# A change to a kernel

A Trainium2 kernel in raw Bass. Each change is traced through the code before it is run; then its result is given, and at the end why.

## The inputs

From the reference program:

~~~python
D_MODEL = 2048
BATCH = 1
SEQ = 256
DEPTH = 2
N_MIXERS = 3
EPS = 1e-6
Q_BLOCK = 128
MLSTM_HEADS = 8
MLSTM_DV = D_MODEL // MLSTM_HEADS
MLSTM_DQK = MLSTM_DV // 2
MLSTM_CHUNK = 128
MLSTM_CONV = 3
MLSTM_QK_CH = 2 * MLSTM_HEADS * MLSTM_DQK
MLSTM_COLS = MLSTM_QK_CH + 2 * MLSTM_HEADS * MLSTM_DV + 4 * MLSTM_HEADS
MLA_HEADS = D_MODEL // 128
MLA_NOPE = 128
MLA_ROPE = 64
MLA_DV = 128
MLA_KV_RANK = 512
ROPE_BASE = 10000.0
MLA_COLS = MLA_HEADS * (MLA_NOPE + MLA_ROPE) + MLA_KV_RANK + MLA_ROPE
DIL_GROUPS = ((128, 1), (512, 4), (2048, 16))
DIL_HEADS = D_MODEL // 256
DIL_DH = 128
DIL_COLS = len(DIL_GROUPS) * 3 * DIL_HEADS * DIL_DH
N_EXPERTS = 16
N_GROUPS = 4
EXPERTS_PER_GROUP = N_EXPERTS // N_GROUPS
TOP_K = 2
D_EXPERT = D_MODEL // 4
kernel_name = "hybrid_mlstm_mla_dilated_moe_encoder"
~~~

The reference program's inputs, by name, type and shape:

~~~text
x: float32 [1, 256, 2048]
norm_mix: float32 [2, 2048]
norm_ffn: float32 [2, 2048]
a_w_in: float32 [1, 2048, 6176]
a_conv_w: float32 [1, 3, 2048]
a_gate_b: float32 [1, 32]
a_out_norm: float32 [1, 2048]
a_w_out: float32 [1, 2048, 2048]
b_w_in: float32 [1, 2048, 3648]
b_kv_norm: float32 [1, 512]
b_w_ukv: float32 [1, 512, 4096]
b_q_norm: float32 [1, 192]
b_k_norm: float32 [1, 192]
b_w_out: float32 [1, 2048, 2048]
c_w_in: float32 [0, 2048, 9216]
c_q_norm: float32 [0, 3, 128]
c_k_norm: float32 [0, 3, 128]
c_w_out: float32 [0, 1024, 2048]
router_w: float32 [2048, 16]
router_b: float32 [16]
moe_w_gate: float32 [2, 16, 2048, 512]
moe_w_up: float32 [2, 16, 2048, 512]
moe_w_down: float32 [2, 16, 512, 2048]
~~~

## The kernel

This version passes the check below. Parts that the changes do not touch are left out, as marked.

~~~python
import concourse.bass as bass
from concourse import mybir
from contextlib import ExitStack
P = 128
D = 2048
SEQ = 256
NT = SEQ // P
DC = D // P
EPS = 1e-6
UNIT_K = 4
UNIT_C = 512
RING = 8
# ... lines 13 to 33 left out
SLOTS = 64
EXTRA = SEQ // SLOTS - 1
OVER_PAIRS = EXTRA * (N_EXP // 2)
PAIR_UNITS = 24
LAYER_PAIRS = PAIRS + OVER_PAIRS
LAYER_GATHERS = LAYER_PAIRS + 1
MIDDLE = PAIRS - 2
C_ID = 0
C_TRI = 128
C_ONE = 256
C_IOTA = 384
C_MASK = 640
C_LT = 896
C_COS = 912
C_SIN = C_COS + 2 * ROPE
C_SUM = C_SIN + 2 * ROPE
C_ALL = C_SUM + 16
MASKED = 1e30
TINY = 1.1754944e-38
V_FFN = 0
V_CONV = 32
V_KV = 80
V_ROWS = 84
V_OUT = 84
V_MIX = 100
V_ALL = 132
U_QK = 0
U_V = U_QK + 16
U_O = U_V + 16
U_AOUT = U_O + 16
U_MOE0 = U_AOUT + 16
WIDE = 2 * RING + 2
ONCE = 2
EARLY = WIDE + ONCE
HALVES = 4
U_CKV = U_MOE0 + PAIRS * PAIR_UNITS
U_PAIRS = U_CKV + 4
U_BOUT = U_PAIRS + 5 * (HEADS_B // 2)
U_MOE1 = U_BOUT + 16
PAIR_Q = 2 * DQ_B
U_ALL = U_MOE1 + PAIRS * PAIR_UNITS
FINE = 56
SINGLES = ({6, 7, 10, 11, *range(EARLY, FINE)}, {6, 7, 10, 11, 12, 13, 14, 15, *range(EARLY, FINE)})
def in_turn(k):
    return k // 4 * 4 + (0, 2, 1, 3)[k % 4]
def before_in_slot(k):
    return k - EARLY if k < 2 * WIDE else k - WIDE
def expert(u):
    return U_MOE0 <= u < U_CKV or u >= U_MOE1
def split(u):
    k, singles = (u - U_MOE0, SINGLES[0]) if u < U_CKV else (u - U_MOE1, SINGLES[1])
    return expert(u) and (k in singles or k >= PAIRS * PAIR_UNITS - HALVES)
def places():
    slots, turns, held = [], [], [0] * EARLY
    def seat(k):
        return k if k < WIDE - ONCE else k + ONCE if k < WIDE else (k - ONCE) % WIDE
    for u in range(U_ALL):
        if u < U_MOE0:
            s = u % RING
        elif u < U_CKV:
            s = seat(u - U_MOE0)
        elif u < U_MOE1:
            s = (u - U_CKV) % RING
        else:
            k = seat(u - U_MOE1)
            s = (k + U_MOE1 - U_CKV) % RING if k < RING else k
        if not expert(u) or s % 2 == 0 or split(u):
            held[s] += 1
        slots.append(s)
        turns.append(held[s])
    return slots, turns
PLACE, TURN = places()
def last_in(s):
    return max(k for k in range(PAIRS * PAIR_UNITS) if PLACE[U_MOE0 + k] == s)
S_CKV = U_MOE0
S_PAIRS = S_CKV + 4
S_BOUT = S_PAIRS + 5 * (HEADS_B // 2)
S_ALL = S_BOUT + 16
ROW = 40
NORMS = ("n0", "n2")
# ... lines 114 to 119 stand in the diff
OVER_DVE = (("sel_ready", OVER_PAIRS + 1), ("xg_ready", 4 * OVER_PAIRS + 4), ("a_ready", 2 * OVER_PAIRS),
            ("sct_ready", OVER_PAIRS), ("x_added", 8 * OVER_PAIRS), ("y_low", 4 * OVER_PAIRS))
def pair_turn(l, i):
    return LAYER_PAIRS * l + i + (OVER_PAIRS if i >= MIDDLE else 0)
def gather_turn(l, i):
    return LAYER_GATHERS * l + i + (OVER_PAIRS + 1 if i >= MIDDLE else 0)
OUT_BANKS = (((6, 7), (0, 1), (2, 3), (0, 1)), ((6, 7), (4, 5), (1, 3), (0, 2)))
HEAD_ORDER = ((0, 0), (0, 1), (0, 2), (1, 0), (1, 1), (1, 2), (0, 3), (1, 3),
              (2, 0), (2, 1), (2, 2), (2, 3), (3, 0), (3, 1), (3, 2), (3, 3))
OUT_ORDER = ((0, 0), (0, 1), (0, 2), (1, 0), (1, 1), (1, 2), (2, 0), (2, 1),
             (0, 3), (1, 3), (2, 2), (2, 3), (3, 0), (3, 1), (3, 2), (3, 3))
N_PAIR = HEADS_B // 2
FIRST_BANKS = (0, 1, 4, 5, 6, 7, 4, 5)
class Chain:
    def __init__(self, eng, sem, base=0):
        self.eng, self.sem, self.base, self.n = eng, sem, base, 0
    def __call__(self, ins):
        self.n += 1
        ins.then_inc(self.sem, 1)
        self.eng.wait_ge(self.sem, self.base + self.n)
def trunk(nc, w, out):
    f32 = mybir.dt.float32
    i32 = mybir.dt.int32
    ALU = mybir.AluOpType
    ACT = mybir.ActivationFunctionType
    AX = mybir.AxisListType
    ds = bass.ds
    ctx = ExitStack()
    with ctx:
        def sb(name, shape, dt=f32):
            return ctx.enter_context(nc.sbuf_tensor(name, shape, dt))
        sems = {}
        def sem(name):
            if name not in sems:
                sems[name] = ctx.enter_context(nc.semaphore(name))
            return sems[name]
        f32r = mybir.dt.float32r
        start = (nc.sbuf_base + 127) // 128 * 128
        top = [start]
        def at(name, offset, shape, dt=f32):
            return nc.alloc_sbuf_tensor_at(name, shape, dt, offset=offset)
        def sb(name, shape, dt=f32):
            n = 4
            for d in shape[1:]:
                n *= d
            offset, top[0] = top[0], top[0] + (n + 31) // 32 * 32
            assert top[0] <= nc.sbuf_usable_end, (name, top[0])
            return at(name, offset, shape, dt)
        X = sb("X", [P, NT, D])
        XN = sb("XN", [P, NT, D])
        XTH = sb("XTH", [P, DC, SEQ], f32r)
        over_at = top[0]
        XTL = sb("XTL", [P, DC, SEQ], f32r)
        HI = [sb(f"HI{s}", [P, UNIT_K, UNIT_C], f32r) for s in range(2)]
        OV = [at(f"OV{s}", over_at + s * UNIT_K * UNIT_C * 4, [P, UNIT_K, UNIT_C]) for s in range(4)]
        OVER_DOUBLE = [at(f"OVD{s}", over_at + 2 * s * UNIT_K * UNIT_C * 4, [P, 2, UNIT_K, UNIT_C]) for s in range(2)]
        WIDE_DOUBLE = at("WIDED", over_at - 2 * UNIT_K * UNIT_C * 4, [P, 2, UNIT_K, UNIT_C])
        DOUBLE = {}
        ring, LO = [], []
        for s in range(RING):
            here = top[0]
            if s % 2 == 0:
                DOUBLE[s] = at(f"DOUBLE{s}", here, [P, 2, UNIT_K, UNIT_C])
            ring.append(sb(f"ring{s}", [P, UNIT_K, UNIT_C]))
            LO.append(at(f"LO{s}", here, [P, UNIT_K, UNIT_C], f32r))
        DOUBLE[RING + 2], DOUBLE[RING + 4], DOUBLE[RING + 6] = OVER_DOUBLE[1], WIDE_DOUBLE, OVER_DOUBLE[0]
        DOUBLE[RING + 8] = sb("SPARE", [P, 2, UNIT_K, UNIT_C])
        CON = sb("CON", [P, C_ALL])
        VEC = sb("VEC", [P, V_ALL])
        RW = sb("RW", [P, DC, N_EXP])
        VFF = sb("VFF", [P, 2, DC])
        RB = sb("RB", [P, N_EXP])
        SSQ = sb("SSQ", [P, 8])
        FLAG = sb("FLAG", [P, 2], i32)
        SM = sb("SM", [P, 2, 8])
        SMA = sb("SMA", [P, 2, NT * HEADS_A])
        MPB = sb("MPB", [P, NT])
        RSB = sb("RSB", [P, SEQ])
        GBC = sb("GBC", [P, 2])
        RST = sb("RST", [P, NT])
        SSB = sb("SSB", [P, NT, D // UNIT_C])
        TRI_R, ONE_R = (sb(f"{n}_R", [P, P], f32r) for n in ("TRI", "ONE"))
        PS = ctx.enter_context(nc.psum_tensor("PS", [P, 8, 512], f32))
# ... lines 203 to 300 left out
        def ps4(bank):
            return PS[:, bank, :].rearrange("p (a b) -> p a b", a=4)
# ... lines 303 to 331 left out
        def _(sp):
            used = sem("unit_used")
            def unit(u, src, i=0):
                if U_CKV <= u < U_CKV + RING:
                    sp.wait_ge(used, U_MOE0 + in_turn(last_in(PLACE[u])) + 1)
                elif u >= RING:
# ... lines 338 to 456 left out
            for i in range(HEADS_B // 2):
                for n in range(4):
                    unit(U_PAIRS + 5 * i + n, b_in[n][:, :, i * PAIR_Q:(i + 1) * PAIR_Q])
                if i == 0:
                    sp.wait_ge(sem("x_final"), 8)
# ... lines 462 to 470 left out
            for d in range(3):
                sp.wait_ge(sem("x_final"), 8 + 2 * d + 2)
                cols = slice(UNIT_C * d, UNIT_C * (d + 1))
                sp.dma_start(rows[:, :, cols], X[:, :, cols]).then_inc(sem("stored"), 16)
            for t in range(NT):
                sp.wait_ge(sem("x_final"), 8 + 6 + t + 1)
# ... lines 477 to 524 left out
        def _(pe):
            used = sem("unit_used")
            def turn_tokens(v, g, t, bank):
                for k in range(4):
                    c = 4 * g + k
                    last = pe.transpose(PS[:, bank, k * P:(k + 1) * P], v[:, t, c * P:(c + 1) * P], IDENT)
# ... lines 531 to 713 left out
                last.then_inc(sem("inter_done"), 1)
                pe.wait_ge(sem("dt_ready"), h + 1)
                if h % 2 == 0 and h:
                    for t in range(NT):
                        pe.wait_ge(sem("xn_ready"), h - 1 + t)
                        turn_tokens(XN, h // 2 - 1, t, 1 - t)
                for j in range(4):
                    d, c = divmod(j, 2)
                    if j >= 2:
                        pe.wait_ge(sem("intra_ready"), 4 * h + j - 1)
                    pe.matmul(PS[:, (5, 2)[j % 2], 0:DV_A + 1], a_["DT"][:, d, c * P:(c + 1) * P],
                              VA[:, c, h, 0:DV_A + 1], start=True, stop=True).then_inc(sem("intra_done"), 1)
            def head_unit(k):
                b, n = HEAD_ORDER[k]
                token_unit(U_AOUT + k, OUT_BANKS[0][b], HTP, UNIT_K * n, n == 0, n == 3, k == 15, chunks("h", n))
            turn, logits, logit_sums = router_side(0, "aout_free", 0)
            pe.wait_ge(sem("router_loaded"), 32)
            pe.wait_ge(sem("o_free"), 2 + HEADS_A)
            for k in range(3):
                head_unit(k)
            pe.wait_ge(sem("intra_ready"), 4 * HEADS_A)
            pe.wait_ge(sem("inter_read"), HEADS_A)
            for t in range(NT):
                pe.wait_ge(sem("xn_ready"), 7 + t)
                turn_tokens(XN, 3, t, 2 + t)
            for k in range(3, 8):
                head_unit(k)
            turn(0)
            pe.wait_ge(sem("xt_tmp"), 8)
            head_unit(8)
            logits(0)
            turn(1)
            head_unit(9)
            logits(1)
            head_unit(10)
            head_unit(11)
            pe.wait_ge(sem("aout_free"), 4)
            head_unit(12)
            turn(2)
            head_unit(13)
            logits(2)
            head_unit(14)
            head_unit(15)
            turn(3)
            logits(3)
            logit_sums()
            def keep_on(bank, *columns):
                for n in columns:
                    pe.matmul(PS[:, bank, 0:n], ONES, X[:, 0, 0:n], start=True, stop=True)
            def route(l):
                keep_on(0, 512, 512, 512)
                pe.wait_ge(sem("mask_ready"), l + 1)
                pe.matmul(PS[:, 1, 0:N_EXP], TRI_R[:, :], MK[:, 0, :], start=True, stop=True)
                pe.matmul(PS[:, 1, N_EXP:2 * N_EXP], ONE_R[:, :], MK[:, 0, :], start=True, stop=False)
                pe.matmul(PS[:, 1, N_EXP:2 * N_EXP], TRI_R[:, :], MK[:, 1, :], start=False, stop=True)\
                    .then_inc(sem("positions"), 1)
                pe.matmul(PS[:, 5, 0:N_EXP], ONE_R[:, :], MK[:, 0, :], start=True, stop=False)
                pe.matmul(PS[:, 5, 0:N_EXP], ONE_R[:, :], MK[:, 1, :], start=False, stop=True)\
                    .then_inc(sem("counts"), 1)
            def turn_final(g):
                for t in range(NT):
                    pe.wait_ge(sem("x_final"), 2 * g + t + 1)
                    turn_tokens(X, g, t, N2_BANKS[g] + t)
            def experts(l, base):
                def order(n):
                    return n // 4 * 4 + 2 * (n % 2) + n // 2 % 2
                def gather(m, j, groups=range(4), first=False):
                    pe.wait_ge(sem(m + "sel_ready"), j + 1)
                    for g in groups:
                        bank = 2 + g % 2
                        if first:
                            pe.wait_ge(sem("xn_ffn"), 8 * l + NT * (g + 1))
                        if g >= 2:
                            pe.wait_ge(sem(m + "xg_ready"), 4 * j + g - 1)
                        for k in range(4):
                            c = 4 * g + k
                            for t in range(NT):
                                last = pe.matmul(PS[:, bank, k * P:(k + 1) * P], XN[:, t, c * P:(c + 1) * P],
                                                 m_["SEL"][:, t, :], start=(t == 0), stop=(t == NT - 1))
                        last.then_inc(sem(m + "gathered"), 1)
# ... lines 794 to 804 stand in the diff
                def pair(m, j, g, following, arrived, slot, consumed, whole, prev, first=False):
                    def finished(mm, n):
                        mm.then_inc(consumed, 1)
                    if not first:
                        pe.wait_ge(sem(m + "xg_ready"), 4 * g + 4)
                    for q in range(2):
                        if first:
                            gather(m, g, (2 * q, 2 * q + 1), True)
                        for up in range(2):
                            for k in range(2):
                                if first and up == 0:
                                    pe.wait_ge(sem(m + "xg_ready"), 4 * g + 2 * q + k + 1)
                                units = [8 * q + 4 * up + 2 * e + k for e in range(2)]
                                for n in units:
                                    arrived(n)
                                for kk in range(UNIT_K):
                                    c = 8 * q + UNIT_K * k + kk
                                    for e in range(2):
                                        last = pe.matmul(PS[64 * e:64 * e + 64, up, :], m_["XG"][:, c, 64 * e:64 * e + 64],
# ... lines 824 to 831 stand in the diff
                        gather(m, following, (0, 1))
                    elif prev:
                        scatter(m, j - 1, 3)
                    pe.wait_ge(sem(m + "a_ready"), 2 * j + 2)
                    for c in range(FC):
                        last = pe.transpose(PS[:, 7, c * P:(c + 1) * P], m_["A"][:, c * P:(c + 1) * P], IDENT)
                    last.then_inc(sem(m + "a_turned"), 1)
                    for t in range(NT):
                        pe.transpose(PS[:, 6, t * P:(t + 1) * P], m_["SELG"][:, t, :], IDENT)
                    for t in range(NT):
                        last = pe.matmul(PS[:, 6, SEQ:SEQ + 2], m_["SELG"][:, t, :], m_["GP"][:, t, :],
# ... lines 843 to 848 stand in the diff
                            arrived(n)
                        for d in range(4):
                            if c == 0 and d == 2:
                                pe.wait_ge(sem(m + "sct_ready"), j + 1)
                            for e in range(2):
                                last = pe.matmul(PS[64 * e:64 * e + 64, 4 + d, :], m_["AT"][:, c, 64 * e:64 * e + 64],
                                                 slot(units[e])[:, d, :], start=(c == 0), stop=(c == FC - 1))
                                if d == 3:
                                    finished(last, units[e])
                            if c == FC - 1 and d < 3:
                                last.then_inc(sem(m + "y_done"), 1)
                            if c == FC - 1 and d == 2 and whole and not following:
                                scatter(m, j, 0, True)
                        if c == 1 and following:
                            gather(m, following, (2, 3))
                    if following:
                        pe.wait_ge(sem(m + "xg_ready"), 4 * following + 4)
                m = "m_"
                def overflow():
                    with pe.Fori(0, EXTRA) as q:
                        with pe.Fori(0, PAIRS) as i:
                            k = q * PAIRS + i
                            j, g = k + MIDDLE + LAYER_PAIRS * l, k + MIDDLE + 1 + LAYER_GATHERS * l
                            for d in range(4):
                                scatter(m, j - 1, d)
                            pe.wait_ge(sem(m + "x_added"), 8 * (j - l))
                            gather(m, g)
                            pair(m, j, g, 0, lambda n: pe.wait_ge(sem(f"over_loaded_{l}_{order(n) % 4}"),
                                                                  16 * (PAIR_UNITS // 4) * k + 16 * (order(n) // 4 + 1)),
                                 lambda n: OV[order(n) % 4], sem(f"over_free_{l}"), False, False)
                    gather(m, gather_turn(l, MIDDLE))
                for i in range(PAIRS):
                    u0 = base + PAIR_UNITS * i
                    def arrived(n):
                        if n % 2 == 0 or split(u0 + n):
                            unit_arrived(pe, u0 + n)
                    if i == MIDDLE:
                        with pe.If(flag > 0):
                            overflow()
                        with pe.Else():
                            pe.drain()
                            for name, total in OVER_PE:
                                pe.sem_inc(sem(m + name), total)
                    if i == MIDDLE - 1:
                        flag = pe.value_load(FLAG[0:1, l:l + 1], min_val=0, max_val=1)
                    last_one = i == PAIRS - 1
                    ahead = 0 if last_one else LAYER_GATHERS * l + i + 1 if i < MIDDLE else gather_turn(l, i + 1)
                    pair(m, pair_turn(l, i), gather_turn(l, i), ahead, arrived, lambda n: in_double(u0 + n), used, True,
                         i > 0, i == 0)
                for d in range(1, 4):
                    scatter(m, pair_turn(l, PAIRS - 1), d, True)
                    if l == 0 and d in (1, 2):
                        turn_final(d - 1)
            route(0)
            experts(0, U_MOE0)
            for n in range(4):
                token_unit(S_CKV + n, (4, 5), XTP, UNIT_K * n, n == 0, n == 3, False, chunks("n2", n), True)
                if n < 2:
                    turn_final(n + 2)
            pe.wait_ge(sem("few_lo"), 2)
            for k in range(DC):
                last = three(PS[0:ROPE, 0, 0:SEQ], [v[:, k, :] for v in WKRP], (XTH[:, k, :], XTL[:, k, :]),
                             k == 0, k == DC - 1)
            last.then_inc(sem("krope_done"), 1)
            def q_unit(i, n):
                if n == 0 and i:
                    pe.wait_ge(sem("q_read"), 2 * i)
                token_unit(S_PAIRS + 5 * i + n, (6, 7), XTP, UNIT_K * n, n == 0, n == 3)
            def kv_unit(i):
                if i:
                    pe.wait_ge(sem("kv_read"), 2 * i)
                token_unit(S_PAIRS + 5 * i + 4, (4, 5), CKT, 0, True, True)
            def out_unit(k):
                b, n = OUT_ORDER[k]
                token_unit(S_BOUT + k, OUT_BANKS[1][b], XTP, UNIT_K * n, n == 0, n == 3, k == 15, ("ot_hi", "ot_ready", n + 1))
            def turn_heads(i):
                pe.wait_ge(sem("qk_normed"), 2 * i + 2)
                if i:
                    pe.wait_ge(sem("o_copied"), 2 * i)
                for p in range(2):
# ... lines 929 to 1027 left out
        def _(act):
# ... lines 1029 to 1237 left out
            squares(0, "x_final", 0, 0)
# ... lines 1239 to 1241 left out
            squares(0, "x_final", 0, 1)
            squares(0, "x_final", 0, 2)
            high(S_CKV + 2)
            final_high(2)
            squares(0, "x_final", 0, 3)
# ... lines 1247 to 1359 left out
        def _(dve):
# ... lines 1361 to 1579 left out
            low(U_AOUT + 2)
            scale_heads(3)
            low(U_AOUT + 3)
            heads_turned(3, (2, 3))
            def add(l, free, until, b):
                for t in range(NT):
                    if b == 3 and t == 0:
                        dve.wait_ge(sem("first_block"), l + 1)
                    else:
                        dve.wait_ge(sem("unit_used"), until)
                    xs = X[:, t, UNIT_C * b:UNIT_C * (b + 1)]
                    tt(xs, PS[:, OUT_BANKS[l][b][t], :], xs, ALU.add).then_inc(sem(free), 1)
            def columns(l, gain, b):
                for t in range(NT):
                    dve.wait_ge(sem("x_turned"), 8 * l + 2 * b + t + 1)
                    tt(XTF[l][:, 4 * b:4 * b + 4, t * P:(t + 1) * P], ps4(4 + t), vec4(gain + 4 * b), ALU.mult)\
                        .then_inc(sem("x_columns"), 1)
            def rooted(n, out, routed=None):
                dve.wait_ge(sem("square_parts"), 8 * (n + 1))
                link(red(SSQ[:, 0:2], SSB[:, :, :], AX.X, ALU.add))
                ts(SSQ[:, 2:4], SSQ[:, 0:2], 1.0 / D, EPS, ALU.mult, ALU.add).then_inc(sem("means"), 1)
                if routed is not None:
                    dve.wait_ge(sem("logit_parts"), 4 * (routed + 1))
                    dve.tensor_copy(PART, PS[:, 6, 0:SEQ]).then_inc(sem("parts_copied"), 1)
                dve.wait_ge(sem("roots"), n + 2)
                dve.reciprocal(out, SSQ[:, 4:6]).then_inc(sem("ffn_norm"), 1)
            def route(l):
                SC, SR, GATE, KEY = (m_[n] for n in ("SC", "SR", "GATE", "KEY"))
                G1, G2, G3, G5, G6 = (m_[f"G{n}"] for n in (1, 2, 3, 5, 6))
                dve.wait_ge(sem("router_loaded"), 32)
                dve.wait_ge(sem("scores"), NT * (l + 1))
                link(tt(SR, SC, RB[:, :].unsqueeze(1).broadcast_to([P, NT, N_EXP]), ALU.add))
                before = CON[:, C_LT:C_LT + 16].rearrange("p (j i) -> p j i", j=4)
                grp = NT * N_GRP
                full = [P, grp, 4, 4]
                g1, g2 = (g.rearrange("p (g j i) -> p g j i", g=grp, j=4) for g in (G1, G2))
                sg = SR.rearrange("p t (g e) -> p (t g) e", g=N_GRP)
                si, sj = sg.unsqueeze(2).broadcast_to(full), sg.unsqueeze(3).broadcast_to(full)
                link(tt(g1, si, sj, ALU.subtract))
                link(tt(g2, g1, before.unsqueeze(1).broadcast_to(full), ALU.is_gt))
                link(red(G3, G2.rearrange("p (a i) -> p a i", i=4), AX.X, ALU.add))
                link(stt(G5, G3, 1.5, SR.rearrange("p t e -> p (t e)"), ALU.is_lt, ALU.mult))
                link(red(G6[:, 0:8], G5.rearrange("p (a i) -> p a i", i=4), AX.X, ALU.add))
                gs = G6[:, 0:8].rearrange("p (t g) -> p t g", t=NT)
                four = [P, NT, 4, 4]
                h1, h2 = (g[:, 0:32].rearrange("p (t j i) -> p t j i", t=NT, j=4) for g in (G1, G2))
                gi, gj = gs.unsqueeze(2).broadcast_to(four), gs.unsqueeze(3).broadcast_to(four)
                link(tt(h1, gi, gj, ALU.subtract))
                link(tt(h2, h1, before.unsqueeze(1).broadcast_to(four), ALU.is_gt))
                link(red(G6[:, 8:16], G2[:, 0:32].rearrange("p (a i) -> p a i", i=4), AX.X, ALU.add))
                link(ts(G6[:, 16:24], G6[:, 8:16], 0.5, None, ALU.is_lt))
                stt(MK[:, :, :].rearrange("p t (g e) -> p (t g) e", g=4), G3.rearrange("p (g e) -> p g e", g=grp), 1.5,
                    G6[:, 16:24].unsqueeze(2).broadcast_to([P, grp, 4]), ALU.is_lt, ALU.mult).then_inc(sem("mask_ready"), 1)
                dve.wait_ge(sem("mask_ready"), l + 1)
                link(tt(GATE, MK[:, :, :], SC, ALU.mult))
                link(red(G5[:, 0:2], GATE, AX.X, ALU.add))
                link(dve.reciprocal(G5[:, 2:4], G5[:, 0:2]))
                link(tt(GATE, GATE, G5[:, 2:4].unsqueeze(2).broadcast_to([P, NT, N_EXP]), ALU.mult))
                dve.wait_ge(sem("positions"), l + 1)
                pos = PS[:, 1, 0:NT * N_EXP].rearrange("p (t e) -> p t e", t=NT)
                link(stt(KEY, pos, 1.0, MK[:, :, :], ALU.add, ALU.mult))
            def counted(l):
                G5 = m_["G5"]
                dve.wait_ge(sem("counts"), l + 1)
                link(red(G5[:, 4:5], PS[:, 5, 0:N_EXP], AX.X, ALU.max))
                ts(FLAG[:, l:l + 1], G5[:, 4:5], float(SLOTS), None, ALU.is_gt).then_inc(sem("routed"), 1)
                dve.wait_ge(sem("routed"), l + 1)
            def experts(l):
                SEL, SELG, KEY, GATE = m_["SEL"], m_["SELG"], m_["KEY"], m_["GATE"]
                def chosen(out, i, first):
                    shape = [P, NT, 2, SLOTS]
                    slots = CON[:, ds(C_IOTA + first, SLOTS)].unsqueeze(1).unsqueeze(1).broadcast_to(shape)
                    return tt(out.rearrange("p t (e s) -> p t e s", e=2), slots,
                              KEY[:, :, ds(2 * i, 2)].unsqueeze(3).broadcast_to(shape), ALU.is_equal)
                def select(m, i, first):
                    chosen(SEL, i, first).then_inc(sem(m + "sel_ready"), 1)
                def select_again(m, j, i, first):
                    chosen(SELG, i, first)
                    dve.tensor_copy(m_["GP"], GATE[:, :, ds(2 * i, 2)])
                def add_block(m, j, d, counted):
# ... lines 1660 to 1666 stand in the diff
                        add_block(m, j, d, m + "x_added")
                def gathered(m, j, groups=range(4)):
                    for g in groups:
                        dve.wait_ge(sem(m + "gathered"), 4 * j + g + 1)
                        tt(m_["XG"][:, 4 * g:4 * g + 4, :], ps4(2 + g % 2),
                           VFF[:, l, 4 * g:4 * g + 4].unsqueeze(2).broadcast_to([P, 4, P]), ALU.mult)\
                            .then_inc(sem(m + "xg_ready"), 1)
                def lows(m, j, last_one=False):
                    for d in range(4):
                        if d == 3 and last_one:
                            add_block(m, j, 0, "x_final")
                        dve.wait_ge(sem(m + "y_ready"), 4 * j + d + 1)
                        stt(YL[:, d, :], PS[:, 4 + d, :], m_["GS"], YH[:, d, :], ALU.mult, ALU.subtract)\
                            .then_inc(sem(m + "y_low"), 1)
                def pair(m, j, following, ahead, products, prev, i, first, low_parts=True, last_one=False):
                    select_again(m, j, i, first)
                    if following:
                        select(m, i + 1, first)
                    if prev:
                        for d in range(4 if following else 3):
                            add_block(m, j - 1, d, m + "x_added")
                    dve.wait_ge(sem(m + "sig"), j + 1)
                    tt(m_["SIG"], PS[:, 0, :], m_["SIG"], ALU.mult).then_inc(sem(m + "a_ready"), 1)
                    dve.wait_ge(sem(m + "a_ready"), 2 * j + 1)
                    products(16)
                    tt(m_["A"].rearrange("p (c k j) -> p c j k", c=2, k=2), PS[:, 1, :].rearrange("p (c j k) -> p c j k", c=2, k=2),
                       m_["SIG"].rearrange("p (c j k) -> p c j k", c=2, k=2), ALU.mult).then_inc(sem(m + "a_ready"), 1)
                    if following:
                        gathered(m, ahead(), (0, 1))
                    elif prev:
                        add_block(m, j - 1, 3, m + "x_added")
                    dve.wait_ge(sem(m + "sel_turned"), j + 1)
                    for e in range(2):
                        dve.tensor_copy(m_["GS"][64 * e:64 * e + 64, :], PS[64 * e:64 * e + 64, 6, SEQ + e:SEQ + e + 1])
                    dve.tensor_copy(SCT[:, :], PS[:, 6, 0:SEQ]).then_inc(sem(m + "sct_ready"), 1)
                    if following:
                        gathered(m, ahead(), (2, 3))
                    if low_parts:
                        lows(m, j, last_one)
                m = "m_"
                base = (U_MOE0, U_MOE1)[l]
                dve.wait_ge(sem("gains_loaded"), 16)
                select(m, 0, 0)
                counted(l)
                gathered(m, gather_turn(l, 0))
                def main(i, j, following, ahead, prev, low_parts=True):
                    pair(m, j, following, lambda: ahead, lambda n: dve.wait_ge(sem("unit_used"), base + PAIR_UNITS * i + n), prev, i, 0,
                         low_parts, not following)
                main(0, pair_turn(l, 0), True, gather_turn(l, 1), False)
                with dve.Fori(1, MIDDLE - 1) as i:
                    main(i, i + LAYER_PAIRS * l, True, i + 1 + LAYER_GATHERS * l, True)
                front = MIDDLE - 1 + LAYER_PAIRS * l
                main(MIDDLE - 1, front, True, MIDDLE + LAYER_GATHERS * l, True, False)
                flag = dve.value_load(FLAG[0:1, l:l + 1], min_val=0, max_val=1)
                with dve.If(flag > 0):
                    lows(m, front)
                    dve.drain().then_inc(sem(f"over_free_{l}"), 4)
                    with dve.Fori(0, EXTRA) as q:
                        with dve.Fori(0, PAIRS) as i:
                            k = q * PAIRS + i
                            j = k + MIDDLE + LAYER_PAIRS * l
                            start = (q + 1) * SLOTS
                            select(m, i, start)
                            added(m, j - 1)
                            gathered(m, k + MIDDLE + 1 + LAYER_GATHERS * l)
                            pair(m, j, False, None, lambda n: dve.wait_ge(sem(f"over_free_{l}"), 4 + PAIR_UNITS * k + n), False, i, start)
                    select(m, MIDDLE, 0)
                    gathered(m, gather_turn(l, MIDDLE))
                with dve.Else():
                    dve.drain()
                    for name, total in OVER_DVE:
                        dve.sem_inc(sem(m + name), total)
                    lows(m, front)
                for i in range(MIDDLE, PAIRS):
                    main(i, pair_turn(l, i), i < PAIRS - 1, gather_turn(l, i + 1), True)
                for d in range(1, 4):
                    add_block(m, pair_turn(l, PAIRS - 1), d, "x_final")
                    if l == 0 and d == 1:
                        final_turned(0)
                        low(S_CKV)
# ... lines 1747 to 1950 left out
~~~

## The check

Each version is built for the chip and then run in the instruction-level simulator with its race detector on. The run must end, and the outputs must be finite and agree with the reference within bounds. A version can fail by a data race, a semaphore race, a deadlock, NaN or inf, wrong values, a read of memory that it has not written, or a refusal by the build. The simulator fills memory that was never written with NaN and refuses most reads of bytes that still belong to an earlier tile. The race detector takes semaphore waits and drains, with what follows from them, as order. Queue order serves between TensorE's matmuls and transposes, except in the row-tile case below; on another engine it does not order a compute instruction's write after an earlier compute instruction's read, whatever the distance. It also counts as data races, when nothing orders them, two engines on one PSUM bank and 32-partition quadrant, reads included; two matmuls from different row tiles of one tiling mode into one bank and quadrant; and two Pool instructions in which different Q7 cores both read or both write the same 16 partitions, the cores being counted from each operand's start partition. A wait on an engine's compute instruction covers its earlier compute instructions. Most reads of SBUF or PSUM bytes last written under another tensor's name are refused, padding included.

## Change 1, to the kernel above

~~~diff
--- before.py
+++ after.py
@@ -114,6 +114,7 @@
 TURNS = ("h", "n2")
 N2_BANKS = (4, 6, 2, 0)
 FINAL_BANKS = (2, 0, 2, 0)
+SCATTER_BANKS = (2, 4, 2, 4)
 OVER_PE = (("gathered", 4 * OVER_PAIRS + 4), ("a_turned", OVER_PAIRS), ("sel_turned", OVER_PAIRS), ("y_done", 3 * OVER_PAIRS),
            ("scattered", 8 * OVER_PAIRS))
 OVER_ACT = (("sig", OVER_PAIRS), ("at_ready", OVER_PAIRS), ("y_ready", 4 * OVER_PAIRS))
@@ -794,11 +795,11 @@
                 def scatter(m, j, d, final=False):
                     pe.wait_ge(sem(m + "y_low"), 4 * j + d + 1)
                     for t in range(NT):
-                        bank = FINAL_BANKS[d] + t if final else 2 + t
+                        bank = FINAL_BANKS[d] + t if final else SCATTER_BANKS[d] + t
                         if d > 1 and final:
                             pe.wait_ge(sem("x_final"), 8 * l + 2 * d + t - 3)
-                        elif d > 0 and not final:
-                            pe.wait_ge(sem(m + "x_added"), 8 * (j - l) + 2 * d + t - 1)
+                        elif d > 1 and not final:
+                            pe.wait_ge(sem(m + "x_added"), 8 * (j - l) + 2 * d + t - 3)
                         pe.matmul(PS[:, bank, :], SCT[:, t * P:(t + 1) * P], YH[:, d, :], start=True, stop=False)
                         pe.matmul(PS[:, bank, :], SCT[:, t * P:(t + 1) * P], YL[:, d, :], start=False, stop=True)\
                             .then_inc(sem(m + "scattered"), 1)
@@ -824,8 +825,10 @@
                                                          slot(units[e])[:, kk, :], start=(c == 0), stop=(c == DC - 1))
                                         if kk == UNIT_K - 1:
                                             finished(last, units[e])
-                                if k == 0 and prev and (following or 2 * q + up < 3):
-                                    scatter(m, j - 1, 2 * q + up)
+                                if k == 0 and up == 0 and prev:
+                                    scatter(m, j - 1, 2 * q)
+                                    if following or q == 0:
+                                        scatter(m, j - 1, 2 * q + 1)
                     if following:
                         if prev:
                             pe.wait_ge(sem(m + "x_added"), 8 * (j - l))
@@ -843,6 +846,8 @@
                                          start=(t == 0), stop=(t == NT - 1))
                     last.then_inc(sem(m + "sel_turned"), 1)
                     pe.wait_ge(sem(m + "at_ready"), j + 1)
+                    if prev and not following:
+                        pe.wait_ge(sem(m + "x_added"), 8 * (j - l))
                     for c in range(FC):
                         units = [16 + 4 * (c // 2) + 2 * e + c % 2 for e in range(2)]
                         for n in units:
@@ -1660,7 +1665,7 @@
                     for t in range(NT):
                         dve.wait_ge(sem(m + "scattered"), 8 * j + 2 * d + t + 1)
                         xs = X[:, t, d * UNIT_C:(d + 1) * UNIT_C]
-                        bank = FINAL_BANKS[d] + t if counted == "x_final" else 2 + t
+                        bank = FINAL_BANKS[d] + t if counted == "x_final" else SCATTER_BANKS[d] + t
                         tt(xs, PS[:, bank, :], xs, ALU.add).then_inc(sem(counted), 1)
                 def added(m, j):
                     for d in range(4):
~~~

### Trace

1. The hunks in order.
 - Constants: a new `SCATTER_BANKS = (2, 4, 2, 4)`. Non-final blocks d=0 and d=2 use banks 2,3. Blocks d=1 and d=3 use banks 4,5.
 - PE `scatter`: takes its bank from that table. The `x_added` wait for d>0 becomes one for d>1 at `8 * (j - l) + 2 * d + t - 3`.
 - PE `pair`, up phase: scatters 0,1 are issued at q=0, up=0, k=0. Scatters 2,3 follow at q=1, up=0, k=0, with 3 left out in the last pair.
 - PE `pair`, before the down loop: a new wait on `x_added` at `8 * (j - l)` for `prev and not following`.
 - DVE `add_block`: reads the same table.

2. Do writer and reader agree on banks? PE writes `SCATTER_BANKS[d] + t`, and DVE reads it whenever `counted` is not "x_final". Non-final scatters are those of j-1 in `pair` and those in `overflow`. They are read by `add_block(m, j - 1, d, m + "x_added")` and by `added`. Final scatters keep `FINAL_BANKS` on both sides. `scattered` is still awaited at `8 * j + 2 * d + t + 1`, and PE still issues d=0,1,2,3 in order, so the counts hold.

3. Reuse inside one group of four, with J as the scattered pair and B = 8(J-l). DVE adds d0t0, d0t1, d1t0, d1t1, bringing the count to B+1 through B+4.
 - d=2, t=0 waits for B+1, so bank 2 has been read. t=1 waits for B+2, so bank 3 has been read.
 - d=3, t=0 waits for B+3, so bank 4 has been read. t=1 waits for B+4, so bank 5 has been read.
 The offset of 3 is correct. The base also holds. A layer gives `x_added` 8 for each pair but its last, whose blocks count into `x_final`, and this is what `- l` takes off.

4. d=0 has no `x_added` wait. Who last read banks 2,3? `gathered` of this pair's gather did, and PE has passed `pe.wait_ge(sem(m + "xg_ready"), 4 * g + 4)` at the pair's start. Older adds were awaited before that gather.

5. d=1 is the new exposure, because it has lost its `x_added` wait and writes banks 4,5. Those banks hold the down results d=0 and d=1 of pair J, which `lows` reads from `PS[:, 4 + d, :]`. The scatter waits for `y_low` at 4J+2, so the DVE reads of both bank 4 and bank 5 are over. Could ACT still be reading them for `YH`? DVE waited for `y_ready` at 4J+d+1 before each low part, and `YH` is an input there. ACT's high parts 0 and 1 are therefore finished. ACT's body is left out; no printed line gives it a later read of banks 4,5. While the scatter runs, lows 2 and 3 touch banks 6 and 7 only, so there is no bank collision.

6. The next writer of banks 4,5 is the down loop of pair j.
 - Middle pair, say i=1, l=0, j=1: after the up phase, `pe.wait_ge(sem(m + "x_added"), 8 * (j - l))` waits for 8, which is every add of pair 0. It stands before the next gather, hence before the down loop.
 - Last pair: that branch is skipped. Scatter 3 is issued under `elif prev`, and its adds might still be reading banks 4,5. The added wait at `8 * (j - l)` precedes `for c in range(FC)` and closes this.
 - Pair 0: `prev` is False, so nothing was scattered.

7. Does the new wait in the last pair deadlock? DVE runs add_blocks 0..2, both `a_ready` products, then `add_block(m, j - 1, 3, ...)`, and only afterwards waits for `sel_turned`. PE issued scatter 3 before its own `a_ready` wait. The block 3 add depends on nothing behind the new wait. No cycle among printed lines.

8. Does the earlier issue of scatters 1 and 3 close a cycle? Scatter 3 now precedes q=1, up=0, k=1, which completes bank 0 and so allows the sigmoid. It needs `y_low` at 4J+4 and the adds of block 1. DVE does all four lows in pair j-1, then add_blocks 0..3, and only then waits for `sig` of j. On DVE nothing needs the later up matmuls. ACT must give `y_ready` 4J+4 before it waits for the next sigmoid's input. If it took that sigmoid first, this would hang. Its order is left out, so the question stays slightly open; the input for high part 3 is ready at the end of pair j-1, well ahead.

9. SBUF operands. `SCT` is rewritten after `sel_turned` of pair j, which PE signals after every scatter of j-1, the last pair's block 3 included. `YL` of pair j needs `y_ready`, hence down results, hence all earlier PE work. `YH` is written from results that PE produces after those scatters. Moving the scatters earlier weakens none of these orders.

10. The middle boundary. `lows(m, front)` runs in either branch on DVE. In Else, DVE adds 8*OVER_PAIRS to `x_added` after the adds of pair MIDDLE-2, which PE had already awaited. At pair MIDDLE, J = MIDDLE-1+OVER_PAIRS for l=0, and the count starts at exactly 8J. A threshold of 8J+1 therefore needs a real add. The `y_low` bulk increment comes to 4J, so 4J+2 needs the real low parts.

11. Overflow. `for d in range(4): scatter(m, j - 1, d)` is followed by a full `x_added` wait, then the gather into 2,3 and a pair with prev False. Banks 4,5 are free before its down loop. In the first iteration scatter 1 is guarded by `lows(m, front)` through `y_low`. DVE's `added(m, j - 1)` comes before its `gathered`, matching PE. After the loop, pair MIDDLE scatters the last overflow pair in the same way.

12. Final blocks. Scatter 0 final writes banks 2,3 within the last down loop. Their last reader is block 2 of j-1, covered by the new full wait. Blocks 1 and 3 use banks 0,1, whose readers precede `y_low` in DVE's stream. `turn_final(0)` into 4,5 comes after the `y_low` waits and after all non-final adds.

13. Accumulation bits. The Trainium skill's PSUM page says that a first matmul clears bits over its whole bank in the quadrants it writes. Scatter opens and closes its group in a bank before another starts there. The open up groups are in banks 0 and 1, apart from 2..5. Down groups open at c=0 over 64-partition halves, in separate quadrants. All contractions cover 128 partitions, so there are no differing row tiles.

14. `unit_used` increments keep their order, since no `finished` call moved. No operand type changes.

15. Weighing: no fault appears in printed lines. The riskiest access is scatter block 1 into banks 4,5, closed by the `y_low` wait at 4J+2. The last pair's down write is closed by the added `x_added` wait. What remains is ACT's unseen order. The forecast is a pass.

Verdict before the run: it passes the check (chance of passing: 90 in 100).

### Result

The version passed the check. It also gave the right result on a Trainium2 chip.

## Why change 1 passed

A near version failed with a data race:

~~~text
PsumBankConflict: PSUM bank conflict (core 0): PE WRITE(PS) and the earlier DVE READ(PS) both use PSUM bank 4, partitions 0-31, and nothing orders them: the earlier instruction is DVE instruction #624 and engine PE is only synchronized with DVE instructions through #623.
Prior Instruction I-12170 : DVE TensorTensor wait:S[m_scattered]>=247 out=[dt.float32@X_49_set+1536:[[4096, 128], [1, 512]]] in=[dt.float32@PS_set+2048:[[4096, 128], [1, 512]], dt.float32@X_49_set+1536:[[4096, 128], [1, 512]]] op=AluOpType.add  update:S[m_x_added]++1
[cut]
~~~

From that version to this one:

~~~diff
--- before.py
+++ after.py
@@ -847,4 +847,6 @@
                     last.then_inc(sem(m + "sel_turned"), 1)
                     pe.wait_ge(sem(m + "at_ready"), j + 1)
+                    if prev and not following:
+                        pe.wait_ge(sem(m + "x_added"), 8 * (j - l))
                     for c in range(FC):
                         units = [16 + 4 * (c // 2) + 2 * e + c % 2 for e in range(2)]
~~~

The new risk is block 3 of the previous pair, now in banks 4 and 5, which the down loop overwrites through `PS[64 * e:64 * e + 64, 4 + d, :]`. With `following`, the older full `x_added` wait already stands before the next gather. The last pair skips that branch and issues block 3 under `elif prev`; there `pe.wait_ge(sem(m + "x_added"), 8 * (j - l))` orders the adds before `for c in range(FC)`.

The near version lacks just this wait. Its message gives the read: `PS_set+2048` is bank 4, `X_49_set+1536` is block 3, and 247 = 8·30 + 7 makes it t=0 of pair 30. The writer is not named; likely it is pair 31's first down matmul, c=0, d=0, e=0. PE was synchronized through #623, likely the second `a_ready` product, the DVE instruction just before the add. The `sct_ready` increment does follow that add on DVE, but PE waits for it only at d=2, after banks 4 and 5 are written. Previously block 3 used banks 2 and 3, which the down matmuls do not write; only the final scatter of block 0 writes them inside that loop, and it comes after the `sct_ready` wait.

The deciding rule, that two engines on one bank and quadrant need an order, stands in the message and on the skill's PSUM page. The near version on a chip: not run.

The trace in hindsight. The forecast was right. Step 6 decided it: the last pair skips the older wait and the added one precedes the down loop.

Step 8's "DVE does all four lows in pair j-1" is false for pair MIDDLE-1, where `low_parts` is False; `lows(m, front)` runs them afterwards, as step 10 has it.

Step 12's "Blocks 1 and 3 use banks 0,1, whose readers precede `y_low`" is false for block 3. Banks 0,1 were last read by block 1's final adds, which follow `lows`; the `x_final` wait at 8l + 3 + t closes it.

Steps 5 and 8 rested on ACT's left-out body. The simulator pass settles that it causes no reported race or hang there.

To carry over. When results move to other PSUM banks, find each next writer of those banks on every branch, the last trip included, and check that a wait on the last reader stands before it.
